# A change to a kernel

A Trainium2 kernel in Tile for eight cores. Each change is traced through the code before it is run; then its result is given, and at the end why.

## The inputs

From the reference program:

~~~python
D_MODEL = 1024
BATCH = 1
SEQ = 256
DEPTH = 2
N_MIXERS = 2
N_HEADS = 16
HEAD_DIM = D_MODEL // N_HEADS
MOBA_BLOCK = 256
MOBA_TOPK = 3
Q_CHUNK = 128
POOL_WINDOWS = (2, 4, 8, 16)
N_POOL_GROUPS = len(POOL_WINDOWS)
POOL_GROUP_DIM = D_MODEL // N_POOL_GROUPS
D_FF = ((8 * D_MODEL // 3 + 127) // 128) * 128
N_ATTN_LAYERS = (DEPTH + N_MIXERS - 1) // N_MIXERS
N_POOL_LAYERS = DEPTH // N_MIXERS
EPS = 1e-6
NEG = -1e30
kernel_name = "hybrid_moba_pool_macaron"
_drawn_inputs = setup_float32
def setup_float32(seed: int = 0) -> dict:
    key = jax.random.key(0)
    ks = jax.random.split(key, 11)
    f32 = jnp.float32
    x = jax.random.normal(ks[0], (BATCH, SEQ, D_MODEL), f32)
    ln_gains = 1.0 + 0.02 * jax.random.normal(ks[1], (DEPTH, 3, D_MODEL), f32)
    ffn_w_gate = jax.random.normal(ks[2], (DEPTH, 2, D_MODEL, D_FF), f32) * D_MODEL ** -0.5
    ffn_w_up = jax.random.normal(ks[3], (DEPTH, 2, D_MODEL, D_FF), f32) * D_MODEL ** -0.5
    ffn_w_down = jax.random.normal(ks[4], (DEPTH, 2, D_FF, D_MODEL), f32) * D_FF ** -0.5
    attn_w_qkv = jax.random.normal(ks[5], (N_ATTN_LAYERS, D_MODEL, 3 * D_MODEL), f32) * D_MODEL ** -0.5
    attn_w_o = jax.random.normal(ks[6], (N_ATTN_LAYERS, D_MODEL, D_MODEL), f32) * D_MODEL ** -0.5
    pool_w = jax.random.normal(ks[7], (N_POOL_LAYERS, N_POOL_GROUPS, POOL_GROUP_DIM, POOL_GROUP_DIM), f32) * POOL_GROUP_DIM ** -0.5
    pool_scale = 1.0 + 0.1 * jax.random.normal(ks[8], (N_POOL_LAYERS, D_MODEL), f32)
    final_gain = 1.0 + 0.02 * jax.random.normal(ks[9], (D_MODEL,), f32)
    return {"x": x, "ln_gains": ln_gains, "ffn_w_gate": ffn_w_gate, "ffn_w_up": ffn_w_up,
            "ffn_w_down": ffn_w_down, "attn_w_qkv": attn_w_qkv, "attn_w_o": attn_w_o,
            "pool_w": pool_w, "pool_scale": pool_scale, "final_gain": final_gain}
def setup_float32(seed=0):
    import zlib
    import numpy as np
    out = dict(_drawn_inputs(seed))
    spreads = {}
    factors = {}
    for name, (base, spread) in spreads.items():
        noise = np.random.default_rng([zlib.crc32(name.encode()), seed]).standard_normal(out[name].shape)
        drawn = base * np.exp(spread * noise) if base else spread * noise
        out[name] = __import__('jax').numpy.asarray(drawn.astype(out[name].dtype))
    for name, factor in factors.items():
        out[name] = (out[name] * factor).astype(out[name].dtype)
    return out
def setup_inputs():
    return {k: jnp.asarray(v).astype(jnp.bfloat16) for k, v in setup_float32(0).items()}
~~~

## The kernel

This version passes the check below.

~~~python
import numpy as np
from concourse import mybir
import concourse.bass as bass
AX = ("core_a", "core_b", "hbm")
D, S, DFF, F = 1024, 256, 2816, 352
EPS = 1e-6
BF = mybir.dt.bfloat16
FP = mybir.dt.float32
ACT = mybir.ActivationFunctionType
ALU = mybir.AluOpType
ENG = mybir.EngineType
def input_shard_spec():
    return {
        "x": (None, None, AX),
        "ln_gains": (None, None, AX),
        "ffn_w_gate": (None, None, None, AX),
        "ffn_w_up": (None, None, None, AX),
        "ffn_w_down": (None, None, AX, None),
        "attn_w_o": (None, None, AX),
        "pool_w": (None, ("core_a", "core_b"), None, "hbm"),
        "pool_scale": (None, AX),
        "final_gain": (AX,),
    }
def _alibi_table():
    q = np.arange(128)[:, None]
    k = np.arange(256)[None, :]
    dist = 128 + q - k
    t = np.zeros((8, 128, 2, 256), np.float32)
    for c in range(8):
        for i in range(2):
            slope = np.float32(2.0 ** (-8.0 * (2 * c + i + 1) / 16))
            t[c, :, i, :] = np.where(dist >= 0, -slope * dist.astype(np.float32), np.float32(-1e30))
    return t
def _pool_table(np_bf):
    t = np.arange(128)[:, None]
    tp = np.arange(128)[None, :]
    out = np.zeros((8, 128, 3, 128), np.float32)
    for c in range(8):
        w = (2, 4, 8, 16)[c // 2]
        d = tp - t
        inwin = (d >= 0) & (d < w)
        out[c, :, 0, :] = np.where(inwin, 1.0 / np.minimum(tp + 1, w), 0.0) - (d == 0)
        out[c, :, 1, :] = np.where(inwin, 1.0 / w, 0.0) - (d == 0)
        d2 = d + 128
        out[c, :, 2, :] = np.where((d2 >= 0) & (d2 < w), 1.0 / w, 0.0)
    return out.astype(np_bf)
def kernel(tc, ins, outs):
    nc = tc.nc
    np_bf = mybir.dt.np(BF) if hasattr(mybir.dt, "np") else None
    if np_bf is None:
        import ml_dtypes
        np_bf = ml_dtypes.bfloat16
    ident_np = np.eye(128, dtype=np.float32)
    t_alibi = nc.inline_tensor(_alibi_table(), name="alibi_tab")
    t_pool = nc.inline_tensor(_pool_table(np_bf), name="pool_tab")
    t_idb = nc.inline_tensor(np.concatenate([ident_np, 0.5 * ident_np], 1).astype(np_bf), name="ident_tab")
    t_idf = nc.inline_tensor(ident_np, name="identf_tab")
    out = outs[0]
    with tc.sbuf_pool(name="sb", bufs=1) as sb, tc.psum_pool(name="ps", bufs=1) as ps:
        cnt = [0]
        ROT = dict(snd=3, s=1, pr=2, dgs=2, ptb=2, o=2, sq=2, xg=4, res=4, resg=4, dg=2, rb=4, gs=2, sl=2, s2=2, a=2,
                   ms=4, rc=4, ot=2, sf=2, junk=2, ssrow=4)
        def T(shape, dt, nm):
            cnt[0] += 1
            if nm in ROT:
                return sb.tile(shape, dt, name=f"{nm}_{cnt[0]}", tag=nm, bufs=ROT[nm])
            return sb.tile(shape, dt, name=f"{nm}_{cnt[0]}")
        def P(shape, tag, dt=FP, bufs=1):
            cnt[0] += 1
            return ps.tile(shape, dt, name=f"p{tag}_{cnt[0]}", tag=tag, bufs=bufs)
        pid = nc.sync.partition_id()
        idb = T([128, 256], BF, "idb")
        idf = T([128, 128], FP, "idf")
        ident, halfid = idb[:, 0:128], idb[:, 128:256]
        onesf = T([128, 128], FP, "onesf")
        onesb = T([128, 1], BF, "onesb")
        mhalf = T([128, 1], FP, "mhalf")
        ones1 = T([1, 128], BF, "ones1")
        xin = [T([128, 128], BF, "xin") for _ in range(2)]
        grow = T([8, 128], BF, "grow")
        gfrow = T([1, 128], BF, "gfrow")
        gcol = T([128, 8], FP, "gcol")
        psg = T([128, 1], FP, "psg")
        gfb = T([128, 128], FP, "gfb")
        alibi = T([128, 2, 256], FP, "alibi")
        pmat = T([128, 3, 128], BF, "pmat")
        wg = [T([128, 8, 384], BF, f"wg{f}") for f in range(4)]
        wu = [T([128, 8, 384], BF, f"wu{f}") for f in range(4)]
        wd = [T([128, 3, 1024], BF, f"wd{f}") for f in range(4)]
        wqkv = T([128, 8, 3, 128], BF, "wqkv")
        wo = T([128, 8, 128], BF, "wo")
        wpool = T([128, 2, 128], BF, "wpool")
        RX = [[T([128, 8, 128], BF, f"rx{n}") for _ in range(2)] for n in range(6)]
        RS = [[T([8, 128], BF, f"rs{n}") for _ in range(2)] for n in range(6)]
        RA = [[T([128, 8, 128], BF, f"ra{n}") for _ in range(2)] for n in range(4)]
        RO = [T([128, 8, 128], BF, "ro") for _ in range(2)]
        RF = [T([128, 8, 65], FP, "rf") for _ in range(2)]
        recvs = [t[:] for g in RX + RS + RA for t in g] + [t[:] for t in RO + RF]
        dma = nc.sync.dma_start
        dma(out=xin[0][:], in_=ins["x"][0, 0:128, :])
        nc.scalar.dma_start(out=idb[:], in_=t_idb[:, :])
        dma(out=xin[1][:], in_=ins["x"][0, 128:256, :])
        nc.scalar.dma_start(out=grow[0:6, :], in_=ins["ln_gains"][:, :, :].rearrange("l i f -> (l i) f"))
        nc.scalar.dma_start(out=grow[6:7, :], in_=ins["pool_scale"][:, :])
        nc.scalar.dma_start(out=idf[:], in_=t_idf[:, :])
        def load_ffn(f):
            l, i = f // 2, f % 2
            g = ins["ffn_w_gate"][l, i].rearrange("(k p) f -> p k f", p=128)
            u = ins["ffn_w_up"][l, i].rearrange("(k p) f -> p k f", p=128)
            for q in range(4):
                dma(out=wg[f][:, 2 * q:2 * q + 2, 0:F], in_=g[:, 2 * q:2 * q + 2, :])
                if f == 0:
                    dma(out=wu[f][:, 2 * q:2 * q + 2, 0:F], in_=u[:, 2 * q:2 * q + 2, :])
            if f != 0:
                for q in range(4):
                    dma(out=wu[f][:, 2 * q:2 * q + 2, 0:F], in_=u[:, 2 * q:2 * q + 2, :])
            for kt in range(3):
                n = 128 if kt < 2 else 96
                dma(out=wd[f][0:n, kt, :], in_=ins["ffn_w_down"][l, i, kt * 128:kt * 128 + n, :])
        load_ffn(0)
        wq_src = ins["attn_w_qkv"][0].rearrange("(k p) f -> p k f", p=128)
        for j in range(3):
            for q in range(2):
                dma(out=wqkv[:, 4 * q:4 * q + 4, j, :], in_=wq_src[:, 4 * q:4 * q + 4, bass.ds(pid * 128 + j * 1024, 128)])
        dma(out=alibi[:], in_=t_alibi[bass.ds(pid, 1)].rearrange("o p a b -> (o p) a b"))
        dma(out=wo[:], in_=ins["attn_w_o"][0].rearrange("(k p) f -> p k f", p=128))
        load_ffn(1)
        load_ffn(2)
        dma(out=wpool[:], in_=ins["pool_w"][0, 0].rearrange("(k p) f -> p k f", p=128))
        dma(out=pmat[:], in_=t_pool[bass.ds(pid, 1)].rearrange("o p a b -> (o p) a b"))
        dma(out=gfrow[:], in_=ins["final_gain"][:].unsqueeze(0))
        load_ffn(3)
        nc.vector.memset(onesf[:], 1.0)
        nc.vector.memset(onesb[:], 1.0)
        nc.vector.memset(ones1[:], 1.0)
        nc.vector.memset(mhalf[:], -0.5)
        for f in range(4):
            nc.vector.memset(wg[f][:, :, F:384], 0.0)
            nc.vector.memset(wu[f][:, :, F:384], 0.0)
        pid_pe = nc.tensor.partition_id()
        grp2 = nc.tensor.snap((pid_pe // 2) * 2) if hasattr(nc.tensor, "snap") else (pid_pe // 2) * 2
        groups = [list(range(8))]
        with tc.collective(replica_groups=groups, shared_outs=recvs, sems=36) as cc, \
                tc.manual_schedule(engines={ENG.PE, ENG.Activation, ENG.DVE, ENG.Pool}):
            sem_i = [0]
            def bcast(dst, src, **kw):
                s = cc.sems[sem_i[0]]
                sem_i[0] += 1
                inc = cc.remote_dma_broadcast_einops(dst, src, remote_sem=s, **kw)
                cc.wait_inc(s, inc, acquire=[dst])
            res = [None, None]
            resg = [None, None]
            rcol = [None, None]
            rbc = [None, None]
            def publish(n, h):
                sq = T([128, 128], BF, "sq")
                nc.scalar.activation(out=sq[:], in_=res[h][:], func=ACT.Square)
                p = P([1, 128], "m", bufs=2)
                nc.tensor.matmul(p[:], lhsT=onesb[:], rhs=sq[:], start=True, stop=True)
                row = T([1, 128], BF, "ssrow")
                nc.vector.tensor_copy(out=row[:], in_=p[:])
                bcast(RS[n][h][:], row[:], repeat="R p f -> S (R p) f")
            def new_x(n, h, p, col, addg):
                xg = T([128, 128], BF, "xg")
                nc.vector.scalar_tensor_tensor(out=xg[:], in0=p, scalar=col, in1=addg, op0=ALU.mult, op1=ALU.add)
                bcast(RX[n][h][:], xg[:], repeat="R p f -> S p R f")
            def prep_resg(n, h):
                rg = T([128, 128], FP, "resg")
                nc.vector.tensor_scalar(out=rg[:], in0=res[h][:], scalar1=gcol[:, n:n + 1], scalar2=None, op0=ALU.mult)
                resg[h] = rg
            def start_x(h):
                p = P([128, 128], "s", dt=BF, bufs=2)
                nc.tensor.transpose(p[:], xin[h][:], ident)
                r = T([128, 128], FP, "res")
                xg = T([128, 128], BF, "xg")
                nc.vector.tensor_scalar(out=xg[:], in0=p[:], scalar1=gcol[:, 0:1], scalar2=None, op0=ALU.mult)
                bcast(RX[0][h][:], xg[:], repeat="R p f -> S p R f")
                nc.vector.tensor_copy(out=r[:], in_=p[:])
                res[h] = r
                publish(0, h)
            def rstd_a(n, h):
                p = P([128, 1], "m", bufs=2)
                nc.tensor.matmul(p[:], lhsT=RS[n][h][:], rhs=onesb[0:8, :], start=True, stop=True)
                v = T([128, 1], FP, "ms")
                nc.vector.tensor_scalar(out=v[:], in0=p[:], scalar1=1.0 / D, scalar2=EPS, op0=ALU.mult, op1=ALU.add)
                rc = T([128, 1], FP, "rc")
                nc.gpsimd.tensor_tensor(out=rc[:], in0=v[:], in1=mhalf[:], op=ALU.pow)
                rcol[h] = rc
            def rstd_b(n, h):
                dg = T([128, 128], FP, "dg")
                nc.vector.tensor_scalar(out=dg[:], in0=idf[:], scalar1=rcol[h][:], scalar2=None, op0=ALU.mult)
                p = P([128, 128], "m", bufs=2)
                nc.tensor.matmul(p[:], lhsT=onesf[:], rhs=dg[:], start=True, stop=True)
                rb = T([128, 128], FP, "rb")
                nc.scalar.activation(out=rb[:], in_=p[:], func=ACT.Copy)
                rbc[h] = rb
            def ffn_gu(f, n, h):
                x = RX[n][h]
                G = P([128, 3, 128], "g")
                U = P([128, 3, 128], "u")
                a = T([128, 3, 128], BF, "a")
                def mm(dst, w, m):
                    for k in range(8):
                        nc.tensor.matmul(dst[:, m, :], lhsT=w[:, k, m * 128:(m + 1) * 128], rhs=x[:, k, :], start=k == 0, stop=k == 7)
                mm(G, wg[f], 0)
                rstd_a(n, h)
                yield
                mm(G, wg[f], 1)
                yield
                rstd_b(n, h)
                mm(G, wg[f], 2)
                rb3 = rbc[h][:].unsqueeze(1).to_broadcast([128, 3, 128])
                gs = T([128, 3, 128], BF, "gs")
                nc.vector.tensor_tensor(out=gs[:], in0=G[:], in1=rb3, op=ALU.mult)
                sl = T([128, 3, 128], BF, "sl")
                nc.scalar.activation(out=sl[:], in_=gs[:], func=ACT.Silu)
                s2 = T([128, 3, 128], BF, "s2")
                nc.vector.tensor_tensor(out=s2[:], in0=sl[:], in1=rb3, op=ALU.mult)
                yield
                for m in range(3):
                    mm(U, wu[f], m)
                    nc.vector.tensor_tensor(out=a[:, m, :], in0=U[:, m, :], in1=s2[:, m, :], op=ALU.mult)
                    yield
                yield a
            def ffn_down(f, h, a):
                snd = T([128, 8, 128], BF, "snd")
                for half in range(2):
                    d = P([128, 4, 128], f"d{half}")
                    for jj in range(4):
                        j = half * 4 + jj
                        for kt in range(3):
                            n = 128 if kt < 2 else 96
                            nc.tensor.matmul(d[:, jj, :], lhsT=wd[f][0:n, kt, j * 128:(j + 1) * 128], rhs=a[0:n, kt, :], start=kt == 0, stop=kt == 2)
                    if half == 0:
                        nc.scalar.activation(out=snd[:, 0:4, :], in_=d[:], func=ACT.Copy)
                    else:
                        nc.vector.tensor_copy(out=snd[:, 4:6, :], in_=d[:, 0:2, :])
                        nc.scalar.activation(out=snd[:, 6:8, :], in_=d[:, 2:4, :], func=ACT.Copy)
                bcast(RA[f][h][:], snd[:], rearrange="R P S F -> S P R F")
            def ffn_sum(f, n, h):
                p = P([128, 128], "s", bufs=2)
                for r in range(8):
                    nc.tensor.matmul(p[:], lhsT=halfid, rhs=RA[f][h][:, r, :], start=r == 0, stop=r == 7)
                new_x(n, h, p[:], gcol[:, n:n + 1], resg[h][:])
                r2 = T([128, 128], FP, "res")
                nc.vector.tensor_tensor(out=r2[:], in0=p[:], in1=res[h][:], op=ALU.add)
                res[h] = r2
                publish(n, h)
            kT = T([128, 256], BF, "kT")
            vv = [T([128, 128], BF, "v") for _ in range(2)]
            qT = [T([128, 128], BF, "qT") for _ in range(2)]
            def attn_qkv(n, h):
                x = RX[n][h]
                pq = P([128, 3, 128], "g")
                for j in (0, 1):
                    for k in range(8):
                        nc.tensor.matmul(pq[:, j, :], lhsT=wqkv[:, k, j, :], rhs=x[:, k, :], start=k == 0, stop=k == 7)
                    if j == 0:
                        rstd_a(n, h)
                rstd_b(n, h)
                for k in range(8):
                    nc.tensor.matmul(pq[:, 2, :], lhsT=x[:, k, :], rhs=wqkv[:, k, 2, :], start=k == 0, stop=k == 7)
                nc.vector.tensor_tensor(out=qT[h][:], in0=pq[:, 0, :], in1=rbc[h][:], op=ALU.mult)
                nc.vector.tensor_tensor(out=kT[:, h * 128:(h + 1) * 128], in0=pq[:, 1, :], in1=rbc[h][:], op=ALU.mult)
                nc.scalar.activation(out=vv[h][:], in_=pq[:, 2, :], func=ACT.Copy, scale=rcol[h][:])
            def attn_core(h):
                nk = 128 * (h + 1)
                s = T([128, 2, 256], FP, "s")
                mx = T([128, 2], FP, "mx")
                nmx = T([128, 2], FP, "nmx")
                sm = T([128, 2], FP, "sm")
                rr = T([128, 2], FP, "rr")
                pr = T([128, 2, 256], BF, "pr")
                dgs = T([128, 2, 128], BF, "dgs")
                pss = []
                for i in range(2):
                    p = P([128, 256], "d%d" % i)
                    nc.tensor.matmul(p[:, 0:nk], lhsT=qT[h][64 * i:64 * i + 64, :], rhs=kT[64 * i:64 * i + 64, 0:nk], start=True, stop=True)
                    pss.append(p)
                for i in range(2):
                    nc.vector.scalar_tensor_tensor(out=s[:, i, 0:nk], in0=pss[i][:, 0:nk], scalar=0.125, in1=alibi[:, i, 256 - nk:256], op0=ALU.mult, op1=ALU.add)
                    nc.vector.tensor_reduce(out=mx[:, i:i + 1], in_=s[:, i, 0:nk], axis=mybir.AxisListType.X, op=ALU.max)
                    nc.vector.tensor_scalar(out=nmx[:, i:i + 1], in0=mx[:, i:i + 1], scalar1=-1.0, scalar2=None, op0=ALU.mult)
                    nc.scalar.activation(out=pr[:, i, 0:nk], in_=s[:, i, 0:nk], func=ACT.Exp, bias=nmx[:, i:i + 1], accum_out=sm[:, i:i + 1])
                for i in range(2):
                    nc.vector.reciprocal(out=rr[:, i:i + 1], in_=sm[:, i:i + 1])
                    nc.vector.tensor_scalar(out=dgs[:, i, :], in0=ident, scalar1=rr[:, i:i + 1], scalar2=None, op0=ALU.mult)
                pt = P([128, 4, 128], "u")
                ptb = T([128, 4, 128], BF, "ptb")
                po = P([128, 128], "s", bufs=2)
                for i in range(2):
                    for b in range(h + 1):
                        nc.tensor.matmul(pt[:, 2 * i + b, :], lhsT=pr[:, i, b * 128:(b + 1) * 128], rhs=dgs[:, i, :], start=True, stop=True)
                    nc.vector.tensor_copy(out=ptb[:, 2 * i:2 * i + h + 1, :], in_=pt[:, 2 * i:2 * i + h + 1, :])
                for i in range(2):
                    for b in range(h + 1):
                        nc.tensor.matmul(po[64 * i:64 * i + 64, :], lhsT=vv[b][:, 64 * i:64 * i + 64], rhs=ptb[:, 2 * i + b, :], start=b == 0, stop=b == h)
                ot = T([128, 128], BF, "ot")
                nc.vector.tensor_copy(out=ot[:], in_=po[:])
                bcast(RO[h][:], ot[:], repeat="R p f -> S p R f")
            def attn_out(n, h):
                p = P([128, 128], "s", bufs=2)
                for k in range(8):
                    nc.tensor.matmul(p[:], lhsT=wo[:, k, :], rhs=RO[h][:, k, :], start=k == 0, stop=k == 7)
                new_x(n, h, p[:], gcol[:, n:n + 1], resg[h][:])
                r2 = T([128, 128], FP, "res")
                nc.vector.tensor_tensor(out=r2[:], in0=p[:], in1=res[h][:], op=ALU.add)
                res[h] = r2
                publish(n, h)
            zz = [T([128, 128], BF, "z") for _ in range(2)]
            def pool_mix(n, h):
                x = RX[n][h]
                p = P([128, 128], "s", bufs=2)
                for k in range(2):
                    nc.tensor.matmul(p[:], lhsT=x[:, bass.ds(grp2 + k, 1), :].rearrange("p o f -> p (o f)"), rhs=wpool[:, k, :], start=k == 0, stop=k == 1)
                rstd_a(n, h)
                nc.scalar.activation(out=zz[h][:], in_=p[:], func=ACT.Copy, scale=rcol[h][:])
                p2 = P([128, 128], "s", bufs=2)
                nc.tensor.matmul(p2[:], lhsT=zz[h][:], rhs=pmat[:, h, :], start=True, stop=h == 0)
                if h:
                    nc.tensor.matmul(p2[:], lhsT=zz[0][:], rhs=pmat[:, 2, :], start=False, stop=True)
                new_x(n + 1, h, p2[:], psg[:], resg[h][:])
                r2 = T([128, 128], FP, "res")
                nc.vector.scalar_tensor_tensor(out=r2[:], in0=p2[:], scalar=gcol[:, 6:7], in1=res[h][:], op0=ALU.mult, op1=ALU.add)
                res[h] = r2
                publish(n + 1, h)
            def last_down(f, h, a):
                snd = T([128, 8, 128], BF, "snd")
                for half in range(2):
                    d = P([128, 4, 128], f"d{half}")
                    for kt in range(3):
                        n = 128 if kt < 2 else 96
                        nc.tensor.matmul(d[:].rearrange("p a b -> p (a b)"), lhsT=a[0:n, kt, :], rhs=wd[f][0:n, kt, half * 512:half * 512 + 512], start=kt == 0, stop=kt == 2)
                    nc.scalar.activation(out=snd[:, 4 * half:4 * half + 2, :], in_=d[:, 0:2, :], func=ACT.Copy)
                    nc.vector.tensor_copy(out=snd[:, 4 * half + 2:4 * half + 4, :], in_=d[:, 2:4, :])
                bcast(RA[f][h][:], snd[:], rearrange="R P S F -> S P R F")
            def last_sum(f, h):
                p = P([128, 128], "s", bufs=2)
                nc.tensor.matmul(p[:], lhsT=res[h][:], rhs=idf[:], start=True, stop=False)
                for r in range(8):
                    nc.tensor.matmul(p[:], lhsT=halfid, rhs=RA[f][h][:, r, :], start=False, stop=r == 7)
                sf = T([128, 65], FP, "sf")
                junk = T([128, 128], BF, "junk")
                nc.vector.tensor_tensor(out=sf[:, 0:64].bitcast(BF), in0=p[:], in1=gfb[:], op=ALU.mult)
                nc.scalar.activation(out=junk[:], in_=p[:], func=ACT.Square, accum_out=sf[:, 64:65])
                bcast(RF[h][:], sf[:], repeat="R p f -> S p R f")
            def last_norm(h):
                ms = T([128, 1], FP, "ms")
                v = T([128, 1], FP, "ms")
                rc = T([128, 1], FP, "rc")
                o = T([128, 1024], BF, "o")
                ss = RF[h][:, :, 64:65].rearrange("p r o -> p (r o)")
                xb = RF[h][:].rearrange("p r f -> p (r f)").bitcast(BF).rearrange("p (r f) -> p r f", r=8)
                nc.vector.tensor_reduce(out=ms[:], in_=ss, axis=mybir.AxisListType.X, op=ALU.add)
                nc.vector.tensor_scalar(out=v[:], in0=ms[:], scalar1=1.0 / D, scalar2=EPS, op0=ALU.mult, op1=ALU.add)
                nc.gpsimd.tensor_tensor(out=rc[:], in0=v[:], in1=mhalf[:], op=ALU.pow)
                ov = o[:].rearrange("p (r f) -> p r f", r=8)
                nc.vector.tensor_scalar(out=ov[:, 0:5], in0=xb[:, 0:5, 0:128], scalar1=rc[:], scalar2=None, op0=ALU.mult)
                nc.scalar.activation(out=ov[:, 5:8], in_=xb[:, 5:8, 0:128], func=ACT.Copy, scale=rc[:])
                dma(out=out[0, h * 128:(h + 1) * 128, :], in_=o[:])
            pt = P([128, 8], "m", dt=BF, bufs=2)
            nc.tensor.transpose(pt[:, 0:7], grow[0:7, :], ident[0:7, 0:7])
            nc.vector.tensor_copy(out=gcol[:, 0:7], in_=pt[:, 0:7])
            start_x(0)
            start_x(1)
            nc.vector.tensor_tensor(out=psg[:], in0=gcol[:, 6:7], in1=gcol[:, 5:6], op=ALU.mult)
            def run_ffn(f, n, prev_tail, last=False, b_pre=None):
                pass
            def drive(g, steps):
                r = None
                for _ in range(steps):
                    r = next(g)
                return r
            def ffn_pair(f, n, nn, mid_a=None, last=False):
                prep_resg(nn, 0) if not last else None
                g = ffn_gu(f, n, 0)
                drive(g, 5)
                if mid_a:
                    mid_a()
                drive(g, 1)
                a = drive(g, 1)
                (last_down if last else ffn_down)(f, 0, a)
                prep_resg(nn, 1) if not last else None
                g = ffn_gu(f, n, 1)
                drive(g, 5)
                if last:
                    last_sum(f, 0)
                else:
                    ffn_sum(f, nn, 0)
                drive(g, 1)
                a = drive(g, 1)
                (last_down if last else ffn_down)(f, 1, a)
            ffn_pair(0, 0, 1)
            prep_resg(2, 0)
            attn_qkv(1, 0)
            ffn_sum(0, 1, 1)
            prep_resg(2, 1)
            attn_core(0)
            attn_qkv(1, 1)
            attn_out(2, 0)
            attn_core(1)
            ffn_pair(1, 2, 3, mid_a=lambda: attn_out(2, 1))
            ffn_pair(2, 3, 4, mid_a=lambda: ffn_sum(1, 3, 1))
            prep_resg(5, 0)
            pool_mix(4, 0)
            ffn_sum(2, 4, 1)
            prep_resg(5, 1)
            pg = P([128, 128], "m", bufs=2)
            nc.tensor.matmul(pg[:], lhsT=ones1[:], rhs=gfrow[:], start=True, stop=True)
            nc.scalar.activation(out=gfb[:], in_=pg[:], func=ACT.Copy)
            ffn_pair(3, 5, None, mid_a=lambda: pool_mix(4, 1), last=True)
            last_norm(0)
            last_sum(3, 1)
            last_norm(1)
~~~

## The check

Each version is built for the chip and then run in the instruction-level simulator with its race detector on. The run must end, and the outputs must be finite and agree with the reference within bounds. A version can fail by a data race, a semaphore race, a deadlock, NaN or inf, wrong values, a read of memory that it has not written, or a refusal by the build. The simulator fills memory that was never written with NaN and refuses most reads of bytes that still belong to an earlier tile. Tile gives a tile its slot at its first write; tiles of one tag take their slots in the order in which the code first writes them, while other ready work may be reordered; a deadlock over slots is found when the kernel is built.

## Change 1, to the kernel above

~~~diff
--- before.py
+++ after.py
@@ -29,7 +29,7 @@
     for c in range(8):
         for i in range(2):
             slope = np.float32(2.0 ** (-8.0 * (2 * c + i + 1) / 16))
-            t[c, :, i, :] = np.where(dist >= 0, -slope * dist.astype(np.float32), np.float32(-1e30))
+            t[c, :, i, :] = np.where(dist >= 0, -8 * slope * dist.astype(np.float32), np.float32(-8e30))
     return t
 def _pool_table(np_bf):
     t = np.arange(128)[:, None]
@@ -77,10 +77,13 @@
         mhalf = T([128, 1], FP, "mhalf")
         ones1 = T([1, 128], BF, "ones1")
         xin = [T([128, 128], BF, "xin") for _ in range(2)]
-        grow = T([8, 128], BF, "grow")
+        grow = T([6, 128], BF, "grow")
+        prow = T([1, 128], BF, "prow")
+        warm = T([128, 1], FP, "warm")
         gfrow = T([1, 128], BF, "gfrow")
         gcol = T([128, 8], FP, "gcol")
         psg = T([128, 1], FP, "psg")
+        pscol = T([128, 1], FP, "pscol")
         gfb = T([128, 128], FP, "gfb")
         alibi = T([128, 2, 256], FP, "alibi")
         pmat = T([128, 3, 128], BF, "pmat")
@@ -99,10 +102,9 @@
         dma = nc.sync.dma_start
         dma(out=xin[0][:], in_=ins["x"][0, 0:128, :])
         nc.scalar.dma_start(out=idb[:], in_=t_idb[:, :])
+        dma(out=grow[:], in_=ins["ln_gains"][:, :, :].rearrange("l i f -> (l i) f"))
         dma(out=xin[1][:], in_=ins["x"][0, 128:256, :])
-        nc.scalar.dma_start(out=grow[0:6, :], in_=ins["ln_gains"][:, :, :].rearrange("l i f -> (l i) f"))
-        nc.scalar.dma_start(out=grow[6:7, :], in_=ins["pool_scale"][:, :])
-        nc.scalar.dma_start(out=idf[:], in_=t_idf[:, :])
+        nc.scalar.activation(out=warm[:], in_=mhalf[:], func=ACT.Silu)
         def load_ffn(f):
             l, i = f // 2, f % 2
             g = ins["ffn_w_gate"][l, i].rearrange("(k p) f -> p k f", p=128)
@@ -125,18 +127,20 @@
         dma(out=alibi[:], in_=t_alibi[bass.ds(pid, 1)].rearrange("o p a b -> (o p) a b"))
         dma(out=wo[:], in_=ins["attn_w_o"][0].rearrange("(k p) f -> p k f", p=128))
         load_ffn(1)
+        dma(out=prow[:], in_=ins["pool_scale"][:, :])
         load_ffn(2)
         dma(out=wpool[:], in_=ins["pool_w"][0, 0].rearrange("(k p) f -> p k f", p=128))
         dma(out=pmat[:], in_=t_pool[bass.ds(pid, 1)].rearrange("o p a b -> (o p) a b"))
         dma(out=gfrow[:], in_=ins["final_gain"][:].unsqueeze(0))
         load_ffn(3)
+        nc.vector.memset(mhalf[:], -0.5)
+        nc.vector.memset(onesb[:], 1.0)
         nc.vector.memset(onesf[:], 1.0)
-        nc.vector.memset(onesb[:], 1.0)
         nc.vector.memset(ones1[:], 1.0)
-        nc.vector.memset(mhalf[:], -0.5)
         for f in range(4):
-            nc.vector.memset(wg[f][:, :, F:384], 0.0)
-            nc.vector.memset(wu[f][:, :, F:384], 0.0)
+            (nc.vector if f == 0 else nc.gpsimd).memset(wg[f][:, :, F:384], 0.0)
+            (nc.vector if f == 0 else nc.gpsimd).memset(wu[f][:, :, F:384], 0.0)
+        nc.vector.tensor_copy(out=idf[:], in_=ident)
         pid_pe = nc.tensor.partition_id()
         grp2 = nc.tensor.snap((pid_pe // 2) * 2) if hasattr(nc.tensor, "snap") else (pid_pe // 2) * 2
         groups = [list(range(8))]
@@ -196,41 +200,51 @@
                 rbc[h] = rb
             def ffn_gu(f, n, h):
                 x = RX[n][h]
-                G = P([128, 3, 128], "g")
-                U = P([128, 3, 128], "u")
+                G = P([128, 2, 128], "g")
+                G2 = P([128, 4, 128], "d0")
+                U = P([128, 2, 128], "u")
+                U2 = P([128, 4, 128], "d1")
                 a = T([128, 3, 128], BF, "a")
+                gs = T([128, 3, 128], BF, "gs")
+                sl = T([128, 3, 128], BF, "sl")
+                s2 = T([128, 3, 128], BF, "s2")
                 def mm(dst, w, m):
                     for k in range(8):
-                        nc.tensor.matmul(dst[:, m, :], lhsT=w[:, k, m * 128:(m + 1) * 128], rhs=x[:, k, :], start=k == 0, stop=k == 7)
-                mm(G, wg[f], 0)
-                rstd_a(n, h)
-                yield
-                mm(G, wg[f], 1)
+                        nc.tensor.matmul(dst, lhsT=w[:, k, m * 128:(m + 1) * 128], rhs=x[:, k, :], start=k == 0, stop=k == 7)
+                def gate(src, lo, hi):
+                    rb = rbc[h][:].unsqueeze(1).to_broadcast([128, hi - lo, 128])
+                    nc.vector.tensor_tensor(out=gs[:, lo:hi, :], in0=src, in1=rb, op=ALU.mult)
+                    nc.scalar.activation(out=sl[:, lo:hi, :], in_=gs[:, lo:hi, :], func=ACT.Silu)
+                    nc.vector.tensor_tensor(out=s2[:, lo:hi, :], in0=sl[:, lo:hi, :], in1=rb, op=ALU.mult)
+                mm(G[:, 0, :], wg[f], 0)
                 yield
                 rstd_b(n, h)
-                mm(G, wg[f], 2)
-                rb3 = rbc[h][:].unsqueeze(1).to_broadcast([128, 3, 128])
-                gs = T([128, 3, 128], BF, "gs")
-                nc.vector.tensor_tensor(out=gs[:], in0=G[:], in1=rb3, op=ALU.mult)
-                sl = T([128, 3, 128], BF, "sl")
-                nc.scalar.activation(out=sl[:], in_=gs[:], func=ACT.Silu)
-                s2 = T([128, 3, 128], BF, "s2")
-                nc.vector.tensor_tensor(out=s2[:], in0=sl[:], in1=rb3, op=ALU.mult)
+                mm(G[:, 1, :], wg[f], 1)
                 yield
-                for m in range(3):
-                    mm(U, wu[f], m)
-                    nc.vector.tensor_tensor(out=a[:, m, :], in0=U[:, m, :], in1=s2[:, m, :], op=ALU.mult)
-                    yield
+                gate(G[:], 0, 2)
+                mm(G2[:, 0, :], wg[f], 2)
+                yield
+                gate(G2[:, 0:1, :], 2, 3)
+                mm(U[:, 0, :], wu[f], 0)
+                yield
+                mm(U[:, 1, :], wu[f], 1)
+                nc.vector.tensor_tensor(out=a[:, 0:2, :], in0=U[:], in1=s2[:, 0:2, :], op=ALU.mult)
+                yield
+                mm(U2[:, 0, :], wu[f], 2)
+                nc.vector.tensor_tensor(out=a[:, 2, :], in0=U2[:, 0, :], in1=s2[:, 2, :], op=ALU.mult)
                 yield a
-            def ffn_down(f, h, a):
+            def ffn_down(f, h, a, between=None):
                 snd = T([128, 8, 128], BF, "snd")
                 for half in range(2):
                     d = P([128, 4, 128], f"d{half}")
-                    for jj in range(4):
-                        j = half * 4 + jj
-                        for kt in range(3):
-                            n = 128 if kt < 2 else 96
-                            nc.tensor.matmul(d[:, jj, :], lhsT=wd[f][0:n, kt, j * 128:(j + 1) * 128], rhs=a[0:n, kt, :], start=kt == 0, stop=kt == 2)
+                    for kts in ((0, 1), (2,)):
+                        for jj in range(4):
+                            j = half * 4 + jj
+                            for kt in kts:
+                                n = 128 if kt < 2 else 96
+                                nc.tensor.matmul(d[:, jj, :], lhsT=wd[f][0:n, kt, j * 128:(j + 1) * 128], rhs=a[0:n, kt, :], start=kt == 0, stop=kt == 2, skip_group_check=True)
+                        if half == 1 and kts == (0, 1) and between:
+                            between()
                     if half == 0:
                         nc.scalar.activation(out=snd[:, 0:4, :], in_=d[:], func=ACT.Copy)
                     else:
@@ -256,8 +270,7 @@
                     for k in range(8):
                         nc.tensor.matmul(pq[:, j, :], lhsT=wqkv[:, k, j, :], rhs=x[:, k, :], start=k == 0, stop=k == 7)
                     if j == 0:
-                        rstd_a(n, h)
-                rstd_b(n, h)
+                        rstd_b(n, h)
                 for k in range(8):
                     nc.tensor.matmul(pq[:, 2, :], lhsT=x[:, k, :], rhs=wqkv[:, k, 2, :], start=k == 0, stop=k == 7)
                 nc.vector.tensor_tensor(out=qT[h][:], in0=pq[:, 0, :], in1=rbc[h][:], op=ALU.mult)
@@ -266,7 +279,6 @@
             def attn_core(h):
                 nk = 128 * (h + 1)
                 s = T([128, 2, 256], FP, "s")
-                mx = T([128, 2], FP, "mx")
                 nmx = T([128, 2], FP, "nmx")
                 sm = T([128, 2], FP, "sm")
                 rr = T([128, 2], FP, "rr")
@@ -278,10 +290,8 @@
                     nc.tensor.matmul(p[:, 0:nk], lhsT=qT[h][64 * i:64 * i + 64, :], rhs=kT[64 * i:64 * i + 64, 0:nk], start=True, stop=True)
                     pss.append(p)
                 for i in range(2):
-                    nc.vector.scalar_tensor_tensor(out=s[:, i, 0:nk], in0=pss[i][:, 0:nk], scalar=0.125, in1=alibi[:, i, 256 - nk:256], op0=ALU.mult, op1=ALU.add)
-                    nc.vector.tensor_reduce(out=mx[:, i:i + 1], in_=s[:, i, 0:nk], axis=mybir.AxisListType.X, op=ALU.max)
-                    nc.vector.tensor_scalar(out=nmx[:, i:i + 1], in0=mx[:, i:i + 1], scalar1=-1.0, scalar2=None, op0=ALU.mult)
-                    nc.scalar.activation(out=pr[:, i, 0:nk], in_=s[:, i, 0:nk], func=ACT.Exp, bias=nmx[:, i:i + 1], accum_out=sm[:, i:i + 1])
+                    nc.vector.tensor_tensor_reduce(out=s[:, i, 0:nk], in0=pss[i][:, 0:nk], in1=alibi[:, i, 256 - nk:256], scale=-0.125, scalar=3.0e38, op0=ALU.add, op1=ALU.min, accum_out=nmx[:, i:i + 1])
+                    nc.scalar.activation(out=pr[:, i, 0:nk], in_=s[:, i, 0:nk], func=ACT.Exp, bias=nmx[:, i:i + 1], scale=-1.0, accum_out=sm[:, i:i + 1])
                 for i in range(2):
                     nc.vector.reciprocal(out=rr[:, i:i + 1], in_=sm[:, i:i + 1])
                     nc.vector.tensor_scalar(out=dgs[:, i, :], in0=ident, scalar1=rr[:, i:i + 1], scalar2=None, op0=ALU.mult)
@@ -313,7 +323,6 @@
                 p = P([128, 128], "s", bufs=2)
                 for k in range(2):
                     nc.tensor.matmul(p[:], lhsT=x[:, bass.ds(grp2 + k, 1), :].rearrange("p o f -> p (o f)"), rhs=wpool[:, k, :], start=k == 0, stop=k == 1)
-                rstd_a(n, h)
                 nc.scalar.activation(out=zz[h][:], in_=p[:], func=ACT.Copy, scale=rcol[h][:])
                 p2 = P([128, 128], "s", bufs=2)
                 nc.tensor.matmul(p2[:], lhsT=zz[h][:], rhs=pmat[:, h, :], start=True, stop=h == 0)
@@ -321,7 +330,7 @@
                     nc.tensor.matmul(p2[:], lhsT=zz[0][:], rhs=pmat[:, 2, :], start=False, stop=True)
                 new_x(n + 1, h, p2[:], psg[:], resg[h][:])
                 r2 = T([128, 128], FP, "res")
-                nc.vector.scalar_tensor_tensor(out=r2[:], in0=p2[:], scalar=gcol[:, 6:7], in1=res[h][:], op0=ALU.mult, op1=ALU.add)
+                nc.vector.scalar_tensor_tensor(out=r2[:], in0=p2[:], scalar=pscol[:], in1=res[h][:], op0=ALU.mult, op1=ALU.add)
                 res[h] = r2
                 publish(n + 1, h)
             def last_down(f, h, a):
@@ -359,56 +368,66 @@
                 nc.scalar.activation(out=ov[:, 5:8], in_=xb[:, 5:8, 0:128], func=ACT.Copy, scale=rc[:])
                 dma(out=out[0, h * 128:(h + 1) * 128, :], in_=o[:])
             pt = P([128, 8], "m", dt=BF, bufs=2)
-            nc.tensor.transpose(pt[:, 0:7], grow[0:7, :], ident[0:7, 0:7])
-            nc.vector.tensor_copy(out=gcol[:, 0:7], in_=pt[:, 0:7])
+            nc.tensor.transpose(pt[:, 0:6], grow[:], ident[0:6, 0:6])
+            nc.vector.tensor_copy(out=gcol[:, 0:6], in_=pt[:, 0:6])
             start_x(0)
             start_x(1)
-            nc.vector.tensor_tensor(out=psg[:], in0=gcol[:, 6:7], in1=gcol[:, 5:6], op=ALU.mult)
-            def run_ffn(f, n, prev_tail, last=False, b_pre=None):
-                pass
+            rstd_a(0, 0)
             def drive(g, steps):
                 r = None
                 for _ in range(steps):
                     r = next(g)
                 return r
-            def ffn_pair(f, n, nn, mid_a=None, last=False):
-                prep_resg(nn, 0) if not last else None
-                g = ffn_gu(f, n, 0)
-                drive(g, 5)
-                if mid_a:
-                    mid_a()
-                drive(g, 1)
-                a = drive(g, 1)
-                (last_down if last else ffn_down)(f, 0, a)
-                prep_resg(nn, 1) if not last else None
-                g = ffn_gu(f, n, 1)
-                drive(g, 5)
-                if last:
-                    last_sum(f, 0)
-                else:
-                    ffn_sum(f, nn, 0)
-                drive(g, 1)
-                a = drive(g, 1)
-                (last_down if last else ffn_down)(f, 1, a)
-            ffn_pair(0, 0, 1)
+            def gu(f, n, h, at=None):
+                g = ffn_gu(f, n, h)
+                for i in range(6):
+                    a = next(g)
+                    if at and i in at:
+                        at[i]()
+                return a
+            prep_resg(1, 0)
+            prep_resg(1, 1)
+            a = gu(0, 0, 0)
+            ffn_down(0, 0, a, between=lambda: rstd_a(0, 1))
+            a = gu(0, 0, 1, {3: lambda: ffn_sum(0, 1, 0)})
+            ffn_down(0, 1, a, between=lambda: rstd_a(1, 0))
             prep_resg(2, 0)
+            nc.scalar.activation(out=warm[:], in_=mhalf[:], func=ACT.Exp)
             attn_qkv(1, 0)
+            attn_core(0)
             ffn_sum(0, 1, 1)
             prep_resg(2, 1)
-            attn_core(0)
+            rstd_a(1, 1)
             attn_qkv(1, 1)
             attn_out(2, 0)
             attn_core(1)
-            ffn_pair(1, 2, 3, mid_a=lambda: attn_out(2, 1))
-            ffn_pair(2, 3, 4, mid_a=lambda: ffn_sum(1, 3, 1))
-            prep_resg(5, 0)
+            nc.scalar.activation(out=warm[:], in_=mhalf[:], func=ACT.Silu)
+            rstd_a(2, 0)
+            prep_resg(3, 0)
+            a = gu(1, 2, 0, {3: lambda: (attn_out(2, 1), prep_resg(3, 1))})
+            ffn_down(1, 0, a, between=lambda: rstd_a(2, 1))
+            a = gu(1, 2, 1, {3: lambda: (ffn_sum(1, 3, 0), prep_resg(4, 0))})
+            ffn_down(1, 1, a, between=lambda: rstd_a(3, 0))
+            a = gu(2, 3, 0, {3: lambda: (ffn_sum(1, 3, 1), prep_resg(4, 1))})
+            ffn_down(2, 0, a, between=lambda: rstd_a(3, 1))
+            pt = P([128, 2], "m", dt=BF, bufs=2)
+            nc.tensor.transpose(pt[:, 0:1], prow[:], ident[0:1, 0:1])
+            nc.vector.tensor_copy(out=pscol[:], in_=pt[:, 0:1])
+            nc.vector.tensor_tensor(out=psg[:], in0=pscol[:], in1=gcol[:, 5:6], op=ALU.mult)
+            pg = P([128, 128], "m", bufs=2)
+            nc.tensor.matmul(pg[:], lhsT=ones1[:], rhs=gfrow[:], start=True, stop=True)
+            nc.scalar.activation(out=gfb[:], in_=pg[:], func=ACT.Copy)
+            a = gu(2, 3, 1, {3: lambda: (ffn_sum(2, 4, 0), prep_resg(5, 0))})
+            ffn_down(2, 1, a, between=lambda: rstd_a(4, 0))
             pool_mix(4, 0)
             ffn_sum(2, 4, 1)
             prep_resg(5, 1)
-            pg = P([128, 128], "m", bufs=2)
-            nc.tensor.matmul(pg[:], lhsT=ones1[:], rhs=gfrow[:], start=True, stop=True)
-            nc.scalar.activation(out=gfb[:], in_=pg[:], func=ACT.Copy)
-            ffn_pair(3, 5, None, mid_a=lambda: pool_mix(4, 1), last=True)
+            rstd_a(5, 0)
+            a = gu(3, 5, 0, {2: lambda: rstd_a(4, 1), 3: lambda: pool_mix(4, 1)})
+            last_down(3, 0, a)
+            rstd_a(5, 1)
+            a = gu(3, 5, 1, {3: lambda: last_sum(3, 0)})
+            last_down(3, 1, a)
             last_norm(0)
             last_sum(3, 1)
             last_norm(1)
~~~

### Trace

1. The diff in order, a line each.
 - `_alibi_table`: entries scaled by 8, masked entries -8e30.
 - Tiles: `grow` [6,128]; new `prow`, `warm`, `pscol`.
 - Start: `grow` loaded on the sync queue, `pool_scale` and `idf` loads removed, and a `Silu` activation from `mhalf` to `warm` added before `load_ffn`.
 - Load of `prow` between `load_ffn(1)` and `load_ffn(2)`; memsets reordered, some moved to GpSimd; `idf` copied from `ident`.
 - `ffn_gu`: tags g, d0, u, d1; `gate` in two parts; `rstd_a` removed.
 - `ffn_down`: kt passes (0,1) then (2), `skip_group_check=True`, a `between` hook.
 - `attn_qkv`, `pool_mix`: `rstd_a` removed; `attn_core`: one `tensor_tensor_reduce`; `pool_mix` reads `pscol`.
 - Driver: `gu`, explicit `rstd_a` and `prep_resg` calls, later transpose of `prow`.

2. ALiBi and attention. The new op forms (qk + 8·alibi)·(-0.125) = -(0.125·qk + alibi), and its min from 3.0e38 gives minus the maximum. A masked entry becomes about +1e30, which is finite. `Exp` with `scale=-1.0, bias=nmx` gives exp(score - max), and masked entries give 0. Only `pss[i]` is a PSUM tensor input and `alibi` is SBUF, so the limit of one PSUM tensor per VectorE instruction holds. This assumes `scale` applies after `op0`, whose definition is not printed. With that reading the signs agree.

3. Gains. `grow[:]` is six rows, all written by one DMA. `pt[:, 0:6]` fills `gcol[:, 0:6]`. Is column 6 still read anywhere? `pool_mix` now uses `scalar=pscol[:]`, and `psg` is made from `pscol` and `gcol[:, 5:6]` before `pool_mix(4, 0)`. `prow` is [1,128] and its transpose [128,1] fits `pt[:, 0:1]`. Closed.

4. The new activation: `nc.scalar.activation(out=warm[:], in_=mhalf[:], func=ACT.Silu)`. Who wrote `mhalf` before it? The code ahead of it is `T([128, 1], FP, "mhalf")`, which writes nothing, and DMAs into `xin[0]`, `idb`, `grow` and `xin[1]`. The only write is `nc.vector.memset(mhalf[:], -0.5)`, which stands after `load_ffn(3)`.
 - Can the scheduler turn the two round? Dependencies follow the order in which the instructions are traced. A read followed by a write of one tile is a write-after-read: the memset waits for the activation, not the reverse. Moving the memset to the front of the memset list leaves it behind the activation.
 - The region is outside `manual_schedule`, but reordering there keeps dependencies. At the activation `mhalf` has had no first write, so its slot has not been given and its bytes hold nothing of this tile. This is a read of unwritten memory on every schedule.
 - Is `warm` used later? No instruction reads it, so values would not spread; the read itself is still a fault under the check. The two later warm-ups, with `Exp` and with `Silu`, come after the memset and are sound.

5. `idf` copy: `nc.vector.tensor_copy(out=idf[:], in_=ident)` follows the DMA of `idb` in program order. Identity values are exact in bf16. The padding memsets on GpSimd write SBUF columns 352 to 383, disjoint from the weight DMAs. Closed.

6. `ffn_gu` banks. Tags m and s have 2 slots each, and g, u, d0, d1 have one each: 8 banks, as before. `G` holds m=0 and m=1 in one bank, but each group of 8 matmuls ends before the next starts, so a clear at the second start loses no unfinished sum. `G2` takes d0 and `U2` takes d1; in `ffn_down` the next d0 is first written after the `gate` read of `G2`, and d1 after the `a[:, 2, :]` product. The single slots are released by reads already issued in order. No cycle is seen.

7. `ffn_down`, half 0. The bank holds `d[:, 0..3, :]`, 4×128 fp32 = 2048 bytes, exactly one bank. Is it safe to leave four groups open?
 - First pass, jj=0: kt=0 with start, kt=1 adds; columns 0–127 have their bits set.
 - jj=1: kt=0 with `start=True`. The Trainium skill's PSUM page says such a matmul clears the written-bits of the whole 2 KiB bank over the quadrants written, keeping the data. The bits of columns 0–127 are now clear.
 - jj=2 and jj=3 repeat this; after the pass only columns 384–511 have their bits set.
 - Second pass, kt=2, start false: jj=0 finds its bits clear and overwrites, losing the kt=0 and kt=1 sums. jj=1 and jj=2 do the same. jj=3 adds correctly.
 - In the old order each jj finished kt=0,1,2 before the next start, so nothing was lost. `skip_group_check=True` only silences a check and does not set bits.
 Three quarters of each half's output keep only 96 of 352 hidden rows. `ffn_down` serves FFN 0, 1 and 2. The values are finite and wrong, far beyond rounding.

8. `rstd_a` placement: is each RS published first, and is `rcol[h]` still right at its use?
 - `rstd_a(0, 0)` follows `start_x(0)`; `rstd_a(0, 1)` runs inside `ffn_down(0, 0)`; `rstd_a(1, 0)` follows `ffn_sum(0, 1, 0)`, called at index 3 of the preceding `gu`.
 - `rstd_a(1, 1)` follows `ffn_sum(0, 1, 1)`. `rstd_a(2, 0)` follows `attn_out(2, 0)`; `rstd_a(2, 1)` follows `attn_out(2, 1)`.
 - `rstd_a(3, 0)`, `(3, 1)` and `(4, 0)` follow their `ffn_sum`. `rstd_a(4, 1)` at index 2 precedes `pool_mix(4, 1)` at index 3, and `rstd_a(5, 1)` comes after it. `rcol[0]` of (5, 0) is not disturbed by h=1. Closed.

9. `prep_resg`: (1,0) and (1,1) before the first `gu`, (2,0) after `ffn_sum(0, 1, 0)`, (3,1) after `attn_out(2, 1)`, (4,0) after `ffn_sum(1, 3, 0)`, and (5,0) after `ffn_sum(2, 4, 0)`. Each is consumed before `resg[h]` is replaced. At most two are live against 4 slots.

10. Semaphores. Broadcasts are 6×2 `RX`, 6×2 `RS`, 4×2 `RA`, 2 `RO` and 2 `RF` = 36, matching `sems=36`. All cores call them in the same order, so each semaphore has one purpose. `attn_core(0)` moved ahead of `ffn_sum(0, 1, 1)` reads no h=1 data: it takes `qT[0]`, `kT[:, 0:128]` and `vv[0]`. Closed.

11. Weighing. Two faults hold on every schedule: the unwritten `mhalf` read in step 4, and the lost partial sums in step 7. The first is among the opening instructions, ahead of any matmul, and an operand never written is caught at the build or as the read executes; the wrong sums show only in the final comparison. The forecast is therefore a failure through a read of memory never written, with wrong values standing behind it.

Verdict before the run: it reads memory that it has not written, or goes out of bounds (chance of passing: 3 in 100).

### Result

The version read memory that it had not written, or went out of bounds.

~~~text
concourse.bass_interp.WorkerFailure: Worker process crashed during simulation: 2 (exit code 1), 3 (exit code 1), 4 (exit code 1), 5 (exit code 1), 6 (exit code 1), 7 (exit code 1), 8 (exit code 1)
Worker 2 raised RuntimeError: Attempt to read data for sbuf tensor mhalf_5_106 (id: 10) accessed memory that's uninitialized
(The other workers' errors are in this exception's `raised`, and on stderr.)
~~~

## Trying a fix

Step 4 found it: the message's uninitialized `mhalf_5_106` (id 10), raised by worker 2, is `mhalf`, read by the `Silu` warm-up before its memset. The memset must come first. Step 7's lost sums are mended too: one bank-clearing start per `d` tile, keeping the passes.

~~~diff
--- before.py
+++ after.py
@@ -105,4 +105,5 @@
         dma(out=grow[:], in_=ins["ln_gains"][:, :, :].rearrange("l i f -> (l i) f"))
         dma(out=xin[1][:], in_=ins["x"][0, 128:256, :])
+        nc.vector.memset(mhalf[:], -0.5)
         nc.scalar.activation(out=warm[:], in_=mhalf[:], func=ACT.Silu)
         def load_ffn(f):
@@ -134,5 +135,4 @@
         dma(out=gfrow[:], in_=ins["final_gain"][:].unsqueeze(0))
         load_ffn(3)
-        nc.vector.memset(mhalf[:], -0.5)
         nc.vector.memset(onesb[:], 1.0)
         nc.vector.memset(onesf[:], 1.0)
@@ -243,5 +243,5 @@
                             for kt in kts:
                                 n = 128 if kt < 2 else 96
-                                nc.tensor.matmul(d[:, jj, :], lhsT=wd[f][0:n, kt, j * 128:(j + 1) * 128], rhs=a[0:n, kt, :], start=kt == 0, stop=kt == 2, skip_group_check=True)
+                                nc.tensor.matmul(d[:, jj, :], lhsT=wd[f][0:n, kt, j * 128:(j + 1) * 128], rhs=a[0:n, kt, :], start=kt == 0 and jj == 0, stop=kt == 2, skip_group_check=True)
                         if half == 1 and kts == (0, 1) and between:
                             between()
~~~

The memset now precedes every read of `mhalf`. In `ffn_down` the first start clears the bank's bits; `jj` 1 to 3 overwrite at `kt` 0 on clear bits, and all later passes add. No tile or semaphore is added, so `sems=36` still fits. The remaining risk is the scaling order inside `tensor_tensor_reduce`, whose definition is not printed, or another fault that the early stop hid. Passing is the likelier outcome. Chance of passing: 77 in 100.

The patched version passed the check.

The run confirms that the patched version passes the whole check; it was not run on a chip. The patch cures both faults: the one `memset` of `mhalf` now precedes its reads, and the first matmul of each `d` tile alone carries `start`. The warm-up now waits for that `memset`; the kt passes and the `between` hook stay. The `start` hunk was not run alone, so its need rests on the written-bit rule.

## Why change 1 failed

The check forbids reading never-written bytes, and a write traced after a read waits for it. Before the change, `mhalf` was first read in `rstd_a`, after its memset, and each `jj` ended before the next start.

On a chip the read alone would do no harm: nothing reads `warm`, and `mhalf` is set before its real uses. The lost sums would give wrong values there too (the Trainium skill's PSUM page).

The trace in hindsight. Step 4 decided it and holds. Step 7's second fault is not shown by the failing run, which stopped before any comparison of values. The patched version does not have it: `start=kt == 0 and jj == 0` leaves one clear per bank, and the later groups find clear bits and overwrite. That edit agrees with step 7, but the old form was not run without the first fault. Step 2 rested on the assumption that `scale` applies after `op0`; the patched version keeps that instruction and agrees with the reference in the simulator, which supports the reading there. Step 11's ranking held: the read came first.

To carry over. When an early warm-up instruction is added that reads an existing constant tile, find the write of that tile in program order before it. When accumulation groups sharing a PSUM bank and quadrant are interleaved over disjoint columns, check that no `start` comes there while another of them is unfinished.
